# A change to a kernel

A Trainium2 kernel in raw Bass. Each change is traced through the code before it is run; then its result is given, and at the end why.

## The inputs

From the reference program:

~~~python
D_MODEL = 1024
BATCH = 1
SEQ = 512
DEPTH = 2
DEC_BATCH = 8
DEC_SEQ = 8
PAST_LEN = 256
PAGE_SIZE = 128
N_HEADS = 4
HEAD_K = 128
HEAD_V = 128
MIX_W = N_HEADS * HEAD_V
N_BRANCH = 4
CHUNK = 64
CONV_W = 4
GDN_CONV_CH = 3 * MIX_W
DIFF_DK = 64
Q_BLOCK = 128
N_KEYS = 128
N_EXPERTS = N_KEYS * N_KEYS
PEER_HEADS = 8
PEER_DK = 128
PEER_TOPK = 16
PEER_BLOCK = 256
EPS = 1e-6
SPLIT_SIZES = (MIX_W, MIX_W, MIX_W, MIX_W,
               MIX_W, MIX_W, MIX_W, MIX_W,
               GDN_CONV_CH, MIX_W, N_HEADS, N_HEADS,
               N_HEADS * 2 * DIFF_DK, N_HEADS * 2 * DIFF_DK, MIX_W,
               N_BRANCH * D_MODEL)
N_IN = sum(SPLIT_SIZES)
kernel_name = 'hybrid_retention_hgrn2_gdn_diffattn_peer_step'
~~~

The reference program's inputs, by name, type and shape:

~~~text
x_prompt: float32 [1, 512, 1024]
x_sample: float32 [8, 8, 1024]
state_ret: float32 [2, 8, 4, 128, 128]
state_hgrn: float32 [2, 8, 4, 128, 128]
state_gdn: float32 [2, 8, 4, 128, 128]
state_gdn_conv: float32 [2, 8, 3, 1536]
cache_k: float32 [2, 20, 128, 4, 2, 64]
cache_v: float32 [2, 20, 128, 4, 128]
page_table: int32 [8, 2]
norm_mix: float32 [2, 1024]
w_in: float32 [2, 1024, 11784]
ret_norm: float32 [2, 512]
hgrn_lb_logits: float32 [2, 512]
hgrn_norm: float32 [2, 512]
gdn_conv: float32 [2, 4, 1536]
gdn_a_log: float32 [2, 4]
gdn_dt_bias: float32 [2, 4]
gdn_norm: float32 [2, 512]
diff_q_norm: float32 [2, 64]
diff_k_norm: float32 [2, 64]
diff_lambda: float32 [2, 4, 64]
diff_norm: float32 [2, 512]
w_branch: float32 [2, 4, 512, 1024]
w_out: float32 [2, 1024, 1024]
norm_ffn: float32 [2, 1024]
peer_wq: float32 [2, 1024, 2048]
peer_keys: float32 [2, 8, 2, 128, 128]
peer_u: float32 [2, 16384, 1024]
peer_v: float32 [2, 16384, 1024]
~~~

## The kernel

This version passes the check below. Parts that the changes do not touch are left out, as marked.

~~~python
import itertools
from contextlib import ExitStack, contextmanager
import numpy as np
import concourse.bass as bass
from concourse import mybir
F32 = mybir.dt.float32
F32R = mybir.dt.float32r
F16 = mybir.dt.float16
U32 = mybir.dt.uint32
I32 = mybir.dt.int32
ALU = mybir.AluOpType
ACT = mybir.ActivationFunctionType
AX_X = mybir.AxisListType.X
P = 128
D = 1024
KD = D // P
DEPTH = 2
SEQ = 512
DEC_B, DEC_T = 8, 8
NS = DEC_B * DEC_T
N = SEQ + NS
TILES = 5
NP_ = TILES * P
HALF = N // 2
NG = P
ND = N - NG
H = 4
LEVELS = 7
# ... lines 29 to 33 left out
DK = 64
# ... lines 35 to 37 left out
PH_HEADS = 8
TOPK = 16
NKEY = 128
FAR = 1e30
BANK = 512
G_SCALE = 4096.0
C_MSK = 0
C_ONES = C_MSK + (1 + LEVELS) * P
# ... lines 46 to 51 left out
GC_W = C_SELB + 1
# ... lines 53 to 74 left out
L_LI, L_OL = L_LB + 1, L_LB + 2
PL_W = L_OL + 1
# ... lines 77 to 79 left out
def stage(nc, *names, shared=(), closing=()):
    with ExitStack() as ctx:
        sems = {n: ctx.enter_context(nc.semaphore(n)) for n in names}
        sems.update(shared)
        with nc.Block(no_gpsimd_drain=True) as block:
            yield block, sems
        numbers = sorted(sems[n].num for n in names + tuple(closing))
        for i in numbers:
            if i - 1 not in numbers:
                nc.sync.sem_clear(range(i, next(j for j in range(i, i + 256) if j not in numbers)))
        nc.all_engine_barrier(sem_only=True)
def chained(engine, sem):
    count = [0]
    def link(instruction):
        count[0] += 1
        instruction.then_inc(sem, 1)
        engine.wait_ge(sem, count[0])
    return link
def bank(T, b, width=BANK):
    return T.ps[:, b * BANK:b * BANK + width]
def halves(T, b):
    return T.ps[:, b * BANK:(b + 2) * BANK].rearrange("p (a c) -> p a c", a=2)[:, :, 0:HALF]
def two(ap):
    return ap[:, 0:N].rearrange("p (a c) -> p a c", a=2)
# ... lines 104 to 115 left out
def pe_ahead(nc, pe, T, s, slots, u, b, banks=1, first=0, count=KD):
    c, a = divmod(u, 2)
    slot, loads = slots[c]
# ... lines 119 to 124 left out
        last = nc.tensor.matmul(bank(T, b)[:, 0:HALF], T.wr[:, slot, k, :], T.xn[:, k, a * HALF:(a + 1) * HALF],
                                start=(k == 0), stop=(k == KD - 1))
    if first + count == KD:
        last.then_inc(s["ahead"], 1)
def load_tile(sp, T, s, l, h, column, slot, after=0):
# ... lines 130 to 133 left out
    for _ in range(count):
        nc.tensor.matmul(bank(T, b)[:, HALF:BANK], T.ones, T.general[:, 0:BANK - HALF], start=True, stop=True)
def act_take(nc, act, T, s, u, b, dst, func=ACT.Copy, scale=1.0, dst_minus=None):
    cols = slice(u % 2 * HALF, (u % 2 + 1) * HALF)
# ... lines 138 to 140 left out
    nc.scalar.activation(dst[:, cols], bank(T, b)[:, 0:HALF], func, scale=scale).then_inc(s["taken"], 1)
def pe_value_tile(nc, T, t, b):
    for k in range(KD):
        last = nc.tensor.matmul(bank(T, b)[:, 0:2 * P], tile(T.xn[:, k, :], t), T.wtm[:, k, :],
                                start=(k == 0), stop=(k == KD - 1))
    return last
# ... lines 147 to 165 stand in the diff
            sp.dma_start(T.wab, T.d["w_ab"][l]).then_inc(s["ab_in"], 16)
            load_tile(sp, T, s, l, 0, HGRN_W + 1, 3)
            sp.dma_start(T.general[:], T.d["gc"]).then_inc(s["const_in"], 16)
            sp.dma_start(T.hc[:], T.d["hc"][0]).then_inc(s["hc_in"], 16)
            sp.dma_start(T.dc, T.d["dc"]).then_inc(s["hc_in"], 16)
            sp.dma_start(T.pt[0:1, :], T.d["page_table"]).then_inc(s["hc_in"], 16)
            sp.wait_ge(s["ahead"], 4)
            sp.dma_start(T.wtm, T.d["w_tm"][l, 0]).then_inc(s["values_in"], 16)
            load_tile(sp, T, s, l, 0, HGRN_W, 2, after=6)
# ... lines 175 to 180 stand in the diff
                pe.wait_ge(s["squared"], k + 1)
                for a in range(2):
                    last = nc.tensor.matmul(bank(T, a)[:, 0:HALF], T.ones, T.sq[:, k, a * HALF:(a + 1) * HALF],
                                            start=(k == 0), stop=(k == KD - 1))
            last.then_inc(s["summed"], 1)
# ... lines 186 to 193 left out
            pe.wait_ge(s["ab_in"], 16)
# ... lines 195 to 201 left out
            pe.wait_ge(s["values_in"], 16)
            for t in range(TILES):
                pe_value_tile(nc, T, t, 2 + t).then_inc(s["valued"], 1)
                if t == 0:
# ... lines 206 to 208 left out
                    for i in range(TILES):
                        last = nc.tensor.transpose(bank(T, 1)[:, i * 2 * H:(i + 1) * 2 * H], tile(gates, i),
                                                   T.ident[0:2 * H, 0:2 * H])
# ... lines 212 to 222 stand in the diff
            nc.scalar.activation(T.rs, T.rs, ACT.Exp, scale=-0.5).then_inc(s["rooted"], 1)
# ... lines 224 to 228 left out
            for a, b in ((0, 7), (1, 0)):
                act.wait_ge(s["ab_done"], a + 1)
                nc.scalar.copy(gates[:, a * HALF:(a + 1) * HALF], bank(T, b)[0:2 * H, 0:HALF]).then_inc(s["ab_kept"], 1)
            def keep_values(t):
                act.wait_ge(s["valued"], t + 1)
                nc.scalar.copy(T.vt[:, t, 0:2 * P], bank(T, 2 + t)[:, 0:2 * P]).then_inc(s["copied"], 1)
# ... lines 235 to 287 left out
        last = nc.tensor.matmul(T.ps[:, t * P:(t + 1) * P], T.kt[:, t, :], values(t), start=True, stop=True)
# ... lines 289 to 293 left out
        last = nc.tensor.matmul(bank(T, 2 + a), T.kt[0:NS, 4, :],
                                T.vx[0:NS, 4 * a:4 * a + 4, :], start=True, stop=True)
# ... lines 296 to 299 left out
        nc.tensor.matmul(o, values(t), tile(T.sc, t), start=True, stop=(t == 0))
        if t:
            nc.tensor.matmul(o, T.st[:, t, :], tile(q_prompt, t), start=False, stop=True)
    nc.tensor.matmul(bank(T, 5, P), values(4), tile(T.sc, 4), start=True, stop=False)
    for b in range(DEC_B):
        last = nc.tensor.matmul(bank(T, 5)[:, b * DEC_T:(b + 1) * DEC_T], T.s_in[:, b, :],
                                q_sample[:, SEQ + b * DEC_T:SEQ + (b + 1) * DEC_T],
                                start=False, stop=(b == DEC_B - 1))
# ... lines 308 to 334 left out
def act_square(nc, act, T, s):
    act.wait_ge(s["o_ready"], 1)
    nc.scalar.activation(T.wk[:, 1, 0:N], bank(T, 4, N), ACT.Square).then_inc(s["o_squared"], 1)
LOG_EXP = "natural_log_exp_and_others"
def act_root(nc, act, T, s, b=6):
    act.wait_ge(s["o_summed"], 1)
    nc.scalar.activation(T.rs, halves(T, b), ACT.Ln, bias=T.eps, scale=1.0 / P).then_inc(s["o_mean"], 1)
    act.wait_ge(s["o_mean"], 1)
    nc.scalar.activation(T.rs, T.rs, ACT.Exp, scale=-0.5).then_inc(s["o_root"], 1)
def pe_finish(nc, pe, T, s, b=6):
    pe.wait_ge(s["o_squared"], 1)
# ... lines 346 to 352 stand in the diff
        link(nc.vector.tensor_tensor(out, out, gate[:, 0:N], ALU.mult))
# ... lines 354 to 357 left out
def retention_stage(nc, T, l, h, slot, late_slot):
# ... lines 359 to 361 left out
    with stage(nc, *W_SEMS, *AHEAD, "small_in", "late_sum", "late_mean", "late_root", "scored", "turned", "sc_ready", *FINISH, *STATES) as (block, s):
        s["w"] = [s["w0"], s["w1"], s["w2"], s["w3"]]
        @block.sync
        def _(sp):
            load_tile(sp, T, s, l, h, HGRN_W + 2, 0)
            sp.dma_start(T.ph[:], T.d["ph"][l, h]).then_inc(s["small_in"], 16)
            load_tile(sp, T, s, l, h, GDN_W, 1)
            load_sample_state(sp, T, s, l, h, T.d["state_ret"])
            sp_states(sp, T, s, l, h, T.d["ret_prompt"], T.d["ret_sample"])
            sp.wait_ge(s["w1"], 16)
# ... lines 372 to 418 left out
        def _(dve):
            link = chained(dve, s["chain_v"])
            dve_spread_values(nc, T, s, T.vt[0:NS, 4, 0:P])
            dve.wait_ge(s["turned"], 1)
            nc.vector.tensor_tensor(T.kt[:], bank(T, 6, NP_).rearrange("p (t k) -> p t k", t=TILES),
                                    T.hc[:, H_KD:H_KD + TILES].unsqueeze(2).to_broadcast([P, TILES, P]),
                                    ALU.mult).then_inc(s["keys_ready"], 1)
            link(nc.vector.tensor_tensor(qd, q, T.hc[:, H_QD:H_QD + NP_], ALU.mult))
# ... lines 427 to 433 stand in the diff
            dve_sample_states(nc, dve, T, s, link, T.hc[:, H_G8:H_G8 + DEC_B])
            dve.wait_ge(s["small_in"], 16)
            dve_finish(nc, dve, T, s, link, T.ph[:, Q_RN:Q_RN + 1], slot, g)
def history(ap):
    return ap[:, SEQ + 3:SEQ + 3 + DEC_B * (DEC_T + 3)].rearrange("p (s t) -> p s t", s=DEC_B)
def act_take_gdn(nc, act, T, s, u, b):
# ... lines 440 to 445 left out
    if a == 0:
        nc.scalar.copy(xp[:, 3:3 + HALF], bank(T, b)[:, 0:HALF]).then_inc(s["taken"], 1)
# ... lines 448 to 464 left out
        def _(sp):
            load_tile(sp, T, s, l, h, GDN_W + 1, 0)
            load_tile(sp, T, s, l, h, GDN_W + 2, 2)
            load_tile(sp, T, s, l, h, GDN_W + 3, 3)
            load_sample_state(sp, T, s, l, h, T.d["state_hgrn"])
            for c in range(3):
                sp.dma_start(history(T.conv[c])[:, :, 0:3], T.d["conv_in"][l, h, c]).then_inc(s["hist_in"], 16)
            load_tile(sp, T, s, l, h, ATT_W, 1, after=2)
            sp_states(sp, T, s, l, h, T.d["hgrn_prompt"], T.d["hgrn_sample"])
            sp.wait_ge(s["hist_in"], 48)
            sp.wait_ge(s["w1"], 16)
# ... lines 476 to 583 left out
def gdn_stage(nc, T, l, h, slot, more):
# ... lines 585 to 588 left out
    sq = (w(6), w(5))
# ... lines 590 to 607 left out
    with stage(nc, *W_SEMS, *AHEAD, *names, *FINISH, *STATES) as (block, s):
# ... lines 609 to 615 left out
        def _(sp):
            load_tile(sp, T, s, l, h, ATT_W + 1, 0)
            load_tile(sp, T, s, l, h, ATT_W + 2, 2)
            if more:
                load_tile(sp, T, s, l, h + 1, RET_W, 3)
            load_sample_state(sp, T, s, l, h, T.d["state_gdn"])
            for c in range(3):
                sp.dma_start(T.d["conv_prompt"][l, h, c], xp[c][:, SEQ:SEQ + 3]).then_inc(s["conv_out"], 16)
                sp.dma_start(T.d["conv_sample"][l, h, c], hist(c)[:, :, DEC_T:DEC_T + 3]).then_inc(s["conv_out"], 16)
            if more:
                sp.wait_ge(s["ahead"], 4)
                sp.dma_start(T.wtm, T.d["w_tm"][l, h + 1]).then_inc(s["values_in"], 16)
                load_tile(sp, T, s, l, h + 1, RET_W + 1, 2, after=7)
                load_tile(sp, T, s, l, h + 1, RET_W + 2, 3, after=9)
                sp.wait_ge(s["values_in"], 16)
            sp.wait_ge(s["conv_out"], 96)
            sp_states(sp, T, s, l, h, T.d["gdn_prompt"], T.d["gdn_sample"])
# ... lines 633 to 874 left out
        def _(dve):
# ... lines 876 to 923 left out
            part = lambda r, n: nc.vector.tensor_tensor(tiled(boff[r % 2], n), tiled(bmat, n), spread(1 + r, n), ALU.mult
# ... lines 925 to 993 left out
    sq = [w(2), w(3)]
# ... lines 995 to 1011 left out
        def _(sp):
            for i in range(DEC_B * PAGES):
                page = sp.value_load(T.pt[0:1, i:i + 1], min_val=0, max_val=N_PHYS - 1)
                sp.dma_start(kv[:, i], T.d["cache_kv"][l, page, h]).then_inc(s["kv_in"], 16)
            if more:
                load_tile(sp, T, s, l, h + 1, HGRN_W, 2)
                load_tile(sp, T, s, l, h + 1, HGRN_W + 1, 3)
                sp.dma_start(T.hc[:], T.d["hc"][h + 1]).then_inc(s["hc_in"], 16)
            sp.dma_start(T.d["v_prompt"][l, h].rearrange("(t p) d -> p t d", p=P),
                         T.vt[:, 0:4, 2 * P:3 * P]).then_inc(s["v_out"], 16)
            sp.dma_start(T.d["v_sample"][l, h], T.vt[0:NS, 4, 2 * P:3 * P]).then_inc(s["v_out"], 16)
            sp.wait_ge(s["qk_ready"], 2)
            sp.dma_start(T.d["k_out"][l, h], k[:, 0:N]).then_inc(s["k_out"], 16)
            sp.wait_ge(s["k_out"], 16)
            sp.wait_ge(s["v_out"], 32)
            if more:
                sp.wait_ge(s["w2"], 16)
                sp.wait_ge(s["w3"], 16)
                sp.wait_ge(s["hc_in"], 16)
# ... lines 1031 to 1244 left out
def merge_stage(nc, T, l):
    KB = KD + 4
    with stage(nc, "w_even", "w_odd", "x_high", "x_low", "b_high", "b_low", "high", "low", "gated", "w_free",
# ... lines 1248 to 1250 left out
        def _(sp):
            sp.dma_start(T.wm[0], T.d["w_merge"][l, 0, 0]).then_inc(w_in[0], 16)
            sp.wait_ge(s["b_low"], 3)
            sp.dma_start(T.wm[1], T.d["w_merge"][l, 0, 1]).then_inc(w_in[1], 16)
            def tiles(m, last):
                for b in range(4):
                    if b < 2 or not last:
                        sp.wait_ge(s["low"], 4 * m + b + 1)
                        sp.dma_start(T.wm[b % 2], T.d["w_merge"][l, m + (b + 2) // 4, (b + 2) % 4]
                                     ).then_inc(w_in[b % 2], 16)
            with sp.Fori(0, KD - 1) as m:
                tiles(m, False)
            tiles(KD - 1, True)
        @block.tensor
        def _(pe):
            def product(bank_at, i, rows, first, high, low):
                for a in range(2):
                    cols = slice(a * HALF, (a + 1) * HALF)
# ... lines 1269 to 1285 left out
        def _(act):
            act.sem_inc(s["w_free"], 2)
            nc.scalar.preload_act_table(ACT.Sigmoid)
            def high(n, i, loads):
                act.wait_ge(w_in[i], 16 * loads)
                act.wait_ge(s["w_free"], n + 1)
                nc.scalar.copy(T.wmh[:, i], T.wm[i]).then_inc(s["high"], 1)
            for k in range(KD):
                nc.scalar.copy(T.xh[:, k, :], T.xn[:, k, 0:N]).then_inc(s["x_high"], 1)
# ... lines 1295 to 1301 stand in the diff
                for b in range(4):
# ... lines 1303 to 1311 left out
        def _(dve):
# ... lines 1313 to 1317 left out
            for k in range(KD):
                dve.wait_ge(s["x_high"], k + 1)
                nc.vector.tensor_tensor(T.xl[:, k, :], T.xn[:, k, 0:N], T.xh[:, k, :].bitcast(F32), ALU.subtract
                                        ).then_inc(s["x_low"], 1)
                if k == 3:
# ... lines 1323 to 1329 stand in the diff
            def tiles(m, last):
                for b in range(4):
# ... lines 1332 to 1337 left out
                    else:
# ... lines 1339 to 1343 left out
                        nc.vector.tensor_tensor(out, T.ma, T.sg[i], ALU.add).then_inc(s["added"], 1)
# ... lines 1345 to 1349 left out
def out_stage(nc, T, l):
    with stage(nc, "w_even", "w_odd", "x_in", "m_high", "m_low", "high", "low", "produced", "added", "squared", "summed",
# ... lines 1352 to 1354 left out
        def _(sp):
            for n in range(KD):
                if n >= 2:
# ... lines 1358 to 1368 stand in the diff
            def total(k):
                pe.wait_ge(s["squared"], k + 1)
# ... lines 1371 to 1373 left out
                last.then_inc(s["summed"], 1)
            for n in range(KD):
# ... lines 1376 to 1378 left out
                for a in range(2):
                    cols = slice(a * HALF, (a + 1) * HALF)
# ... lines 1381 to 1422 left out
        def _(dve):
# ... lines 1424 to 1435 left out
            for n in range(KD):
                dve.wait_ge(s["produced"], n + 3)
                row = two(T.h[:, n, :])
# ... lines 1439 to 1449 left out
CH = 32
CHUNKS = ND // CH
GT = 8
BEATS = CH // GT
WRING = 4
LEAD = 3
# ... lines 1456 to 1461 left out
SLOTS = PH_HEADS * TOPK
# ... lines 1463 to 1472 left out
ROWS = 2 * TILES * TOPK
# ... lines 1474 to 1489 left out
def lookup_stage(nc, T, l):
# ... lines 1491 to 1493 left out
    with stage(nc, "raw0", "raw1", "raw2", "raw3", "keys_in", "high", "low", "used", "drained", "scored", "kept",
# ... lines 1495 to 1498 left out
               shared=T.bridge) as (block, s):
        raw_in = (s["raw0"], s["raw1"], s["raw2"], s["raw3"])
        g_out = (s["g0"], s["g1"], s["g2"], s["g3"])
        w_out = (s["w_even"], s["w_odd"])
# ... lines 1503 to 1526 left out
        def _(sp):
# ... lines 1528 to 1548 left out
            def beats(cc, last):
                for i in range(2):
                    for b in range(BEATS):
                        k = 8 * cc + BEATS * i + b
                        slot = (b + LEAD) % WRING
                        sp.wait_ge(s["low"], TILES_STATIC + k + LEAD + 1)
                        sp.dma_start(T.raw[:, slot], T.d["u"][l, U_STATIC + k + LEAD + WRING]
                                     ).then_inc(raw_in[slot], 16)
# ... lines 1557 to 1562 left out
                                         ).then_inc(g_out[3], 16)
                    if last and i:
# ... lines 1565 to 1571 stand in the diff
            for t in range(U_TAIL):
                n = TILES_STATIC + BEATS_ALL + t
# ... lines 1574 to 1583 left out
                done = s["g_tail"] if r >= NKEY - 4 else g_out[r % 4]
                sp.dma_start(T.d["gd"][r // 4, :, r % 4], T.go[:, r % 4]).then_inc(done, 16)
# ... lines 1586 to 1592 stand in the diff
                    for row in range(4):
                        sp.wait_ge(g_out[row], 32)
# ... lines 1595 to 1685 left out
        def _(act):
            act.sem_inc(s["drained"], 2)
            act.sem_inc(s["kept"], 2)
            act.sem_inc(s["evicted"], 2)
# ... lines 1690 to 1696 left out
            def keep(j):
# ... lines 1698 to 1728 left out
            def beats(cc):
                for i in range(2):
                    for b in range(BEATS):
# ... lines 1732 to 1737 left out
                        nc.scalar.activation(T.go[:, b], bank(T, 2 * (b % 2), ND), ACT.Gelu).then_inc(s["drained"], 1)
                        if b == 0:
                            act.wait_ge(w_out[i], 16 * cc + 16)
# ... lines 1741 to 1747 stand in the diff
            act.sem_inc(w_out[1], 16)
            act.wait_ge(s["dotted"], EARLY_DOTS)
# ... lines 1750 to 1770 left out
        def _(dve):
            dve.sem_inc(s["summed"], 1)
# ... lines 1773 to 1818 left out
            def best(values, idx, scores, n, plan):
                rows = range(scores.shape[1])
# ... lines 1821 to 1842 left out
            def pair_sums():
                side = T.t1.rearrange("p (t z) a -> p t z a", z=2)
# ... lines 1845 to 1886 left out
            for h in range(PH_HEADS):
# ... lines 1888 to 1902 left out
                cols = slice(h * TOPK, (h + 1) * TOPK)
# ... lines 1904 to 1910 left out
            rows = [P, TILES * PH_HEADS, TOPK]
# ... lines 1912 to 1943 left out
                nc.vector.tensor_tensor(T.oh[:, o, 2], T.eq2[:, o], one(3), ALU.mult).then_inc(s["rows"], 1)
# ... lines 1945 to 1967 left out
            for t in range(U_TAIL):
# ... lines 1969 to 1979 left out
                if t == 4:
                    dve.wait_ge(s["early_g"], 16)
                    dve.wait_ge(s["early_w"], 16)
                    rows, factors = weights(T, 0)
                    nc.vector.tensor_tensor(rows, rows, factors, ALU.mult).then_inc(s["weighed"], 1)
                if t == 6:
                    dve.wait_ge(s["a_high"], 1)
# ... lines 1987 to 1990 left out
            late = slice(SLOTS - TAIL_DOTS, SLOTS)
# ... lines 1992 to 2001 stand in the diff
        rows_in = (s["u0"], s["u1"], s["u2"], s["u3"])
        @block.gpsimd
        def _(pool):
            table = T.d["v"].rearrange("l e p d -> (l e p) d")
            for j in range(SLOTS):
                if j >= GRING:
                    pool.wait_ge(s["blended"], j - GRING + 1)
                gather_rows(nc, T, table, j, T.gt[j % GRING]).then_inc(rows_in[j % GRING], 16)
            for b in range(GRING):
                pool.wait_ge(rows_in[b], 16 * SLOTS // GRING)
            pool.dma_reset()
        @block.sync
        def _(sp):
            def steps(p, first, last):
                for x in range(BLOCK):
                    if not last:
# ... lines 2018 to 2024 stand in the diff
                        sp.wait_ge(s["a_low"], BLOCK * p + 4 * part + 4)
                        sp.dma_start(T.gb[part], T.d["gd"][2 * p + part + 2]).then_inc(g_in[part], 16)
                        sp.dma_start(T.wb[part], T.d["wd"][2 * p + part + 2]).then_inc(w_in[part], 16)
            for x in range(WRING, BLOCK):
                sp.dma_start(T.vr[x], T.d["v"][l, x]).then_inc(v_in[x], 16)
            steps(0, True, False)
# ... lines 2031 to 2048 stand in the diff
                            out, coef = bank(T, m, ND), gp[:, r % BLOCK, 0:ND]
# ... lines 2050 to 2052 left out
                        last = nc.tensor.matmul(out, vp[:, r % 4, m * P:(m + 1) * P], coef,
                                                start=(r == 0 and vp is T.vh and gp is T.xh),
# ... lines 2055 to 2069 stand in the diff
            act.sem_inc(s["v_high"], LEAD)
            def a_high(p, x):
                nc.scalar.copy(T.xh[:, x, 0:ND], T.gb[x // 4][:, x % 4]).then_inc(s["a_high"], 1)
# ... lines 2073 to 2092 left out
        def _(dve):
# ... lines 2094 to 2100 left out
            def weigh(p, part, loads):
# ... lines 2102 to 2104 left out
                rows, factors = weights(T, part)
                nc.vector.tensor_tensor(rows, rows, factors, ALU.mult).then_inc(s["weighed"], 1)
# ... lines 2107 to 2109 left out
                    nc.vector.tensor_scalar(T.acc, T.gt[x], T.gact[:, 0:1], None, ALU.mult).then_inc(s["blended"], 1)
# ... lines 2111 to 2117 left out
            def steps(p, first, last):
                for x in range(BLOCK):
# ... lines 2120 to 2124 left out
                    if not last or y < BLOCK:
                        dve.wait_ge(s["v_high"], BLOCK * p + y + 1)
                        nc.vector.tensor_tensor(T.vl[:, y % 4], T.vr[y % BLOCK], T.vh[:, y % 4].bitcast(F32),
                                                ALU.subtract).then_inc(s["v_low"], 1)
# ... lines 2129 to 2133 left out
            steps(BLOCKS - 1, False, True)
# ... lines 2135 to 2147 stand in the diff
    with ExitStack() as keep:
        def sb(ctx, name, shape, dt=F32, side=None):
            return ctx.enter_context(nc.sbuf_tensor(name, shape, dt, side=side))
        T.ps = keep.enter_context(nc.psum_tensor("ps", [P, 8 * BANK], F32))
# ... lines 2152 to 2168 stand in the diff
            with ExitStack() as ctx:
                T.xn = sb(ctx, "xn", [P, KD, NP_])
# ... lines 2171 to 2177 stand in the diff
                    row = lambda i: T.pr[:, i, :]
                    T.hgrn = [row(0), row(1), row(2), row(3)]
# ... lines 2180 to 2191 left out
                    T.cols = sb(sub, "cols", [P, 40])
# ... lines 2193 to 2205 left out
                    T.wr = sb(sub, "wr", [P, 4, KD, P])
# ... lines 2207 to 2215 stand in the diff
                    T.dc = sb(sub, "dc", [P, DC_W])[:]
# ... lines 2217 to 2219 left out
                parts = sb(layer, "parts", [P, 2 * KD, N], F32R, side="right")
# ... lines 2221 to 2227 stand in the diff
                    T.brh = sb(merging, "brh", [P, 16, N], F32R, side="right")
                    T.brl = sb(merging, "brl", [P, 16, N], F32R, side="right")
# ... lines 2230 to 2235 left out
                T.wm = sb(ctx, "wo", [P, 2, KD, P])
                T.wmh = sb(ctx, "woh", [P, 2, KD, P], F32R)
# ... lines 2238 to 2253 stand in the diff
                third = sb(peer, "third", [P, 2 * 2 * NP_])
                T.keys = first.rearrange("p (j c) -> p j c", c=P)
                T.eq = second[:, 0:2 * NP_].bitcast(F16)
                T.xdup = second[:, 0:D].rearrange("p (k a n) -> p k a n", k=KD, a=2)
                T.qt = [second[:, (2 + i) * NP_:(3 + i) * NP_] for i in range(2)]
                T.scr = third.rearrange("p (h t z k) -> p h t z k", h=2, t=TILES, z=2)
                T.gt = [third[:, 0:D], third[:, D:2 * D], second[:, 0:D], second[:, D:2 * D]]
                wb0 = sb(peer, "wb0", [P, CHUNKS, 4, CH])
                T.xrow = sb(peer, "xrow", [P, D])[:]
# ... lines 2263 to 2284 stand in the diff
                    T.i1f = sb(ctx, "i1f", [P, 2 * TILES, TOPK], F16)[:]
                    T.posu = sb(ctx, "posu", [P, TILES, TOPK], U32)[:]
                    T.lev = sb(ctx, "lev", [P, TILES, TOPK], U32)[:]
# ... lines 2288 to 2293 left out
                    T.found = sb(ctx, "found", [P, 3, TILES, P])
                    T.spare = sb(ctx, "spare", [P, 1])[:]
# ... lines 2296 to 2307 stand in the diff
    key, qry = p[:, None], p[None, :]
    gc = np.zeros((P, GC_W), f)
# ... lines 2310 to 2355 left out
    layer = np.zeros((DEPTH, 3), f)
    for l in range(DEPTH):
        li = 0.8 - 0.6 * np.exp(-0.3 * l)
        layer[l] = (float(l > 0), li, 1.0 - li)
    return gc, dc, hc.astype(f), layer
def lay_out(i):
    c = np.ascontiguousarray
    i = {k: np.asarray(v) for k, v in i.items()}
    gc, dc, hc, layer = constants()
# ... lines 2365 to 2375 left out
    cols = (rq, rk, rg, hq, hf, hg, gq, gk, gv, gg, dq, dk, dv)
# ... lines 2377 to 2418 left out
def kernel(**inputs):
# ... lines 2420 to 2424 left out
    for name, a in arrays.items():
# ... lines 2426 to 2432 stand in the diff
    r = _run(nc, [{f"in_{n}": a for n, a in arrays.items()}], core_ids=[0])
# ... lines 2434 to 2445 left out
~~~

## The check

Each version is built for the chip and then run in the instruction-level simulator with its race detector on. The run must end, and the outputs must be finite and agree with the reference within bounds. A version can fail by a data race, a semaphore race, a deadlock, NaN or inf, wrong values, a read of memory that it has not written, or a refusal by the build. The simulator fills memory that was never written with NaN and refuses most reads of bytes that still belong to an earlier tile.

## Change 1, to the kernel above

~~~diff
--- before.py
+++ after.py
@@ -147,19 +147,18 @@
 RET_W, HGRN_W, GDN_W, ATT_W = 0, 3, 6, 10
 AHEAD = ("ahead", "taken")
 W_SEMS = ("w0", "w1", "w2", "w3")
+Y_PARTS = 4
+def y_rows(i):
+    return slice(2 * i, 2 * i + 2)
 def entry_stage(nc, T, l):
-    names = ("x0", "x1", "x2", "x3", "pl_in", "ab_in", "const_in", "hc_in", "values_in", "squared", "summed", "scaled",
+    names = ("pl_in", "ab_in", "const_in", "hc_in", "values_in", "squared", "summed", "scaled",
              "rooted", "normed", "zeroed", "lam_ready", "exp_done", "al_done", "ab_done", "ab_kept", "ab_turned",
              "a_ready", "a_abs", "sp_exp", "sp_in", "sp_ln", "b_done", "valued", "copied", "chain_v")
     gates = T.sq[0:2 * H].rearrange("p k n -> p (k n)")[:, 0:NP_]
-    with stage(nc, *W_SEMS, *AHEAD, *names) as (block, s):
+    with stage(nc, *W_SEMS, *AHEAD, *names, shared=T.kept, closing=T.kept) as (block, s):
         s["w"] = [s["w0"], s["w1"], s["w2"], s["w3"]]
-        x_in = (s["x0"], s["x1"], s["x2"], s["x3"])
         @block.sync
         def _(sp):
-            for i in range(4):
-                sp.dma_start(T.h[:, 2 * i:2 * i + 2, :], T.d["xs"][2 * i:2 * i + 2].rearrange("m p n -> p m n")
-                             ).then_inc(x_in[i], 16)
             sp.dma_start(T.pl[:], T.d["pl"][l]).then_inc(s["pl_in"], 16)
             for c in range(3):
                 load_tile(sp, T, s, l, 0, RET_W + c, c)
@@ -175,6 +174,7 @@
             sp.wait_ge(s["hc_in"], 48)
             sp.wait_ge(s["w3"], 16)
             sp.wait_ge(s["w2"], 32)
+            sp.wait_ge(s["y_out"], 16 * Y_PARTS)
         @block.tensor
         def _(pe):
             for k in range(KD):
@@ -212,11 +212,9 @@
                     last.then_inc(s["ab_turned"], 1)
         @block.scalar
         def _(act):
+            for k in range(KD):
+                nc.scalar.activation(T.sq[:, k, :], T.h[:, k, :], ACT.Square).then_inc(s["squared"], 1)
             nc.scalar.preload_act_table_set(LOG_EXP)
-            for k in range(KD):
-                if k % 2 == 0:
-                    act.wait_ge(x_in[k // 2], 16)
-                nc.scalar.activation(T.sq[:, k, :], T.h[:, k, :], ACT.Square).then_inc(s["squared"], 1)
             act.wait_ge(s["summed"], 1)
             nc.scalar.activation(T.rs, halves(T, 0), ACT.Ln, bias=T.eps, scale=1.0 / D).then_inc(s["scaled"], 1)
             act.wait_ge(s["scaled"], 1)
@@ -346,7 +344,7 @@
     wide_product(nc, T, b, lambda k: T.ones, lambda k: T.wk[:, 1, :], 1).then_inc(s["o_summed"], 1)
 def dve_finish(nc, dve, T, s, link, gain, slot, gate):
     dve.wait_ge(s["o_root"], 1)
-    out = T.br[:, slot, :].rearrange("p a n -> p (a n)")
+    out = T.br[slot]
     link(nc.vector.scalar_tensor_tensor(out=two(out), in0=two(bank(T, 4, N)), scalar=gain, in1=T.rs,
                                         op0=ALU.mult, op1=ALU.mult))
     if gate is not None:
@@ -427,7 +425,7 @@
             nc.vector.tensor_tensor(T.sc, bank(T, 4, NP_), T.hc[:, H_RM:H_RM + NP_], ALU.mult).then_inc(s["sc_ready"], 1)
             if late_slot is not None:
                 dve.wait_ge(s["late_root"], 1)
-                link(nc.vector.scalar_tensor_tensor(out=two(T.br[:, late_slot, :].rearrange("p a n -> p (a n)")),
+                link(nc.vector.scalar_tensor_tensor(out=two(T.br[late_slot]),
                                                     in0=two(T.late), scalar=T.cols[:, 8:9], in1=T.rs,
                                                     op0=ALU.mult, op1=ALU.mult))
             dve_prompt_states(nc, dve, T, s, link, T.hc[:, H_GT:H_GT + TILES])
@@ -1295,7 +1293,7 @@
                 if k == 3:
                     high(0, 0, 1)
             for r in range(16):
-                nc.scalar.copy(T.brh[:, r, :], T.br[:, r, :]).then_inc(s["b_high"], 1)
+                nc.scalar.copy(T.brh[:, r, :], T.br[r]).then_inc(s["b_high"], 1)
                 if r == 11:
                     high(1, 1, 1)
             def tiles(m, last):
@@ -1323,7 +1321,7 @@
                     low(0, 0)
             for r in range(16):
                 dve.wait_ge(s["b_high"], r + 1)
-                nc.vector.tensor_tensor(T.brl[:, r, :], T.br[:, r, :], T.brh[:, r, :].bitcast(F32), ALU.subtract
+                nc.vector.tensor_tensor(T.brl[:, r, :], T.br[r], T.brh[:, r, :].bitcast(F32), ALU.subtract
                                         ).then_inc(s["b_low"], 1)
                 if r == 11:
                     low(1, 1)
@@ -1358,11 +1356,11 @@
                     sp.wait_ge(s["low"], n - 1)
                 sp.dma_start(T.wm[:, n % 2], T.d["w_out"][l, n]).then_inc(w_in[n % 2], 16)
                 if n == 1:
-                    sp.dma_start(T.h, T.d["xs"].rearrange("m p n -> p m n")).then_inc(s["x_in"], 16)
+                    sp.dma_start(T.h, T.d["y"].rearrange("m p n -> p m n")).then_inc(s["x_in"], 16)
             for n in range(WRING):
                 sp.dma_start(T.raw[:, n], T.d["w_query"][l, n]).then_inc(s["next_in"], 16)
             sp.wait_ge(s["added"], KD + 2)
-            sp.dma_start(T.d["xs"].rearrange("m p n -> p m n"), T.h).then_inc(s["x_out"], 16)
+            sp.dma_start(T.d["y"].rearrange("m p n -> p m n"), T.h).then_inc(s["x_out"], 16)
             sp.wait_ge(s["next_in"], 16 * WRING)
         @block.tensor
         def _(pe):
@@ -1565,7 +1563,7 @@
                         continue
                     sp.wait_ge(s["evicted"], BEATS * (2 * cc + i) + BEATS + 2)
                     sp.dma_start(T.d["wd"][:, :, 2 * cc + i].rearrange("b p r n -> p b (r n)"),
-                                 T.wt[:, i].rearrange("p (b r) n -> p b (r n)", r=4)).then_inc(w_out[i], 16)
+                                 T.wt[i].rearrange("p (b r) n -> p b (r n)", r=4)).then_inc(w_out[i], 16)
             with sp.Fori(0, LOOPS - 1) as cc:
                 beats(cc, False)
             beats(LOOPS - 1, True)
@@ -1586,7 +1584,7 @@
                 if t == 0:
                     sp.wait_ge(s["evicted"], BEATS_ALL + 2)
                     sp.dma_start(T.d["wd"][:, :, CHUNKS - 1].rearrange("b p r n -> p b (r n)"),
-                                 T.wt[:, 1].rearrange("p (b r) n -> p b (r n)", r=4)).then_inc(w_out[1], 16)
+                                 T.wt[1].rearrange("p (b r) n -> p b (r n)", r=4)).then_inc(w_out[1], 16)
                 if t == 1:
                     for i in range(2):
                         sp.wait_ge(w_out[i], 16 * LOOPS + 16)
@@ -1741,7 +1739,7 @@
                         act.wait_ge(s["summed"], k + 2)
                         for z in range(2):
                             cols = slice(GT * b + 4 * z, GT * b + 4 * z + 4)
-                            half = nc.scalar.copy(T.wt[:, i, :, cols].rearrange("p e n -> p n e"),
+                            half = nc.scalar.copy(T.wt[i][:, :, cols].rearrange("p e n -> p n e"),
                                                   bank(T, 4 + 2 * (b % 2) + z).rearrange("p (t e) -> p t e", t=4))
                         half.then_inc(s["evicted"], 1)
             act.sem_inc(w_out[0], 16)
@@ -1992,10 +1990,11 @@
             link(nc.vector.tensor_tensor(T.gact[:, late], T.gact[:, late], T.gw[:, late], ALU.mult))
 def weights(T, part):
     return T.gb[part].rearrange("p r (c n) -> p r c n", n=CH), T.wb[part].rearrange("p c r n -> p r c n")
+JOIN_AT = 3
 def value_stage(nc, T, l):
-    with stage(nc, "h_in", "h_out", "w0", "w1", "g0", "g1", "v0", "v1", "v2", "v3", "v4", "v5", "v6", "v7", "weighed", "a_high",
+    with stage(nc, "h_in", "w0", "w1", "g0", "g1", "v0", "v1", "v2", "v3", "v4", "v5", "v6", "v7", "weighed", "a_high",
                "a_low", "v_high", "v_low", "v_used", "u0", "u1", "u2", "u3", "blended", "finished", "joined", "evicted",
-               shared=T.bridge, closing=T.bridge) as (block, s):
+               shared=T.bridge | T.kept, closing=T.bridge) as (block, s):
         w_in = (s["w0"], s["w1"])
         g_in = (s["g0"], s["g1"])
         v_in = (s["v0"], s["v1"], s["v2"], s["v3"], s["v4"], s["v5"], s["v6"], s["v7"])
@@ -2018,7 +2017,7 @@
                         sp.wait_ge(s["v_low"], BLOCK * p + x + 1)
                         sp.dma_start(T.vr[x], T.d["v"][l, BLOCK * p + x + BLOCK]).then_inc(v_in[x], 16)
                     if first and x == 2:
-                        sp.dma_start(T.h[:], T.d["xs"].rearrange("m p n -> p m n")).then_inc(s["h_in"], 16)
+                        sp.dma_start(T.h, T.d["y"].rearrange("m p n -> p m n")).then_inc(s["h_in"], 16)
                         sp.wait_ge(s["g_tail"], 64)
                     if not last and x in (1, 5):
                         part = x // 4
@@ -2031,18 +2030,23 @@
             with sp.Fori(1, BLOCKS - 1) as p:
                 steps(p, False, False)
             steps(BLOCKS - 1, False, True)
-            sp.wait_ge(s["evicted"], KD + 1)
-            for g in range(2):
-                rows = slice(4 * g, 4 * g + 4)
-                sp.dma_start(T.d["xs"][rows].rearrange("m p n -> p m n"), T.h[:, rows]).then_inc(s["h_out"], 16)
-                sp.dma_start(T.d["y"][rows].rearrange("m p n -> p m n"), T.h[:, rows]).then_inc(s["h_out"], 16)
-            sp.wait_ge(s["h_out"], 64)
+            for i in range(Y_PARTS):
+                sp.wait_ge(s["evicted"], max(JOIN_AT + 2, 2 * i + 3))
+                sp.dma_start(T.d["y"][y_rows(i)].rearrange("m p n -> p m n"), T.h[:, y_rows(i)]
+                             ).then_inc(s["y_out"], 16)
         @block.tensor
         def _(pe):
+            def join(out, m, a):
+                return nc.tensor.matmul(out, T.acc[:, m * P:(m + 1) * P], T.ident[:, (1 - a) * NS:(2 - a) * NS],
+                                        start=(a == 1), stop=(a == 1))
             for r in range(NKEY):
                 pe.wait_ge(s["v_low"], r + 1)
                 pe.wait_ge(s["a_low"], r + 1)
                 ends = r == NKEY - 1
+                if ends:
+                    pe.wait_ge(s["blended"], SLOTS)
+                    for m in range(KD):
+                        join(bank(T, m)[:, ND:SEQ], m, 0)
                 for m in range(KD):
                     for vp, gp in ((T.vh, T.xh), (T.vh, T.xl), (T.vl, T.xh)):
                         if r:
@@ -2055,15 +2059,13 @@
                                                 stop=(ends and vp is T.vl))
                     if ends:
                         last.then_inc(s["finished"], 1)
+                    if ends and m == JOIN_AT:
+                        pe.wait_ge(s["evicted"], 1)
+                        for row in range(KD):
+                            last = join(bank(T, 0)[:, row * NS:(row + 1) * NS], row, 1)
+                        last.then_inc(s["joined"], 1)
                 if not ends:
                     last.then_inc(s["v_used"], 1)
-            pe.wait_ge(s["blended"], SLOTS)
-            pe.wait_ge(s["evicted"], 2)
-            for m in range(KD):
-                for a in range(2):
-                    last = nc.tensor.matmul(T.ps[:, m * NG + a * NS:m * NG + (a + 1) * NS], T.acc[:, m * P:(m + 1) * P],
-                                            T.ident[:, (1 - a) * NS:(2 - a) * NS], start=True, stop=True)
-            last.then_inc(s["joined"], 1)
         @block.scalar
         def _(act):
             act.sem_inc(s["a_high"], 1)
@@ -2135,13 +2137,14 @@
             dve.wait_ge(s["h_in"], 16)
             for m in range(KD):
                 dve.wait_ge(s["finished"], m + 1)
-                nc.vector.scalar_tensor_tensor(out=T.h[:, m, 0:ND], in0=bank(T, m, ND), scalar=1.0 / G_SCALE,
-                                               in1=T.h[:, m, 0:ND], op0=ALU.mult, op1=ALU.add
+                nc.vector.scalar_tensor_tensor(out=T.h[:, m, 0:SEQ], in0=bank(T, m), scalar=1.0 / G_SCALE,
+                                               in1=T.h[:, m, 0:SEQ], op0=ALU.mult, op1=ALU.add
                                                ).then_inc(s["evicted"], 1)
-            dve.wait_ge(s["joined"], 1)
-            nc.vector.scalar_tensor_tensor(out=T.h[:, :, ND:N], in0=T.ps[:, 0:KD * NG].rearrange("p (m n) -> p m n", m=KD),
-                                           scalar=1.0 / G_SCALE, in1=T.h[:, :, ND:N], op0=ALU.mult, op1=ALU.add
-                                           ).then_inc(s["evicted"], 1)
+                if m == JOIN_AT:
+                    dve.wait_ge(s["joined"], 1)
+                    nc.vector.scalar_tensor_tensor(out=T.h[:, :, SEQ:N], in0=bank(T, 0).rearrange("p (m n) -> p m n", m=KD),
+                                                   scalar=1.0 / G_SCALE, in1=T.h[:, :, SEQ:N], op0=ALU.mult, op1=ALU.add
+                                                   ).then_inc(s["evicted"], 1)
 def program(nc, d):
     T = Memory()
     T.d = d
@@ -2152,17 +2155,24 @@
         core = sb(keep, "core", [P, 2, P])
         T.ident, T.ones = core[:, 0, :], core[:, 1, :]
         T.eps = sb(keep, "eps", [P, 1])[:]
-        with stage(nc, "x_in", "filled") as (block, s):
+        hold = sb(keep, "hold", [P, KD * N])
+        T.h = hold.rearrange("p (k n) -> p k n", k=KD)
+        T.kept = {"y_out": keep.enter_context(nc.semaphore("y_out"))}
+        with stage(nc, "x_in", "filled", shared=T.kept) as (block, s):
             @block.vector
             def _(dve):
                 nc.vector.memset(T.eps, EPS).then_inc(s["filled"], 1)
                 dve.wait_ge(s["filled"], 1)
             @block.sync
             def _(sp):
-                sp.dma_start(d["xs"], d["x"]).then_inc(s["x_in"], 16)
+                sp.dma_start(T.ones, d["gc"][:, C_ONES:C_ONES + P]).then_inc(s["x_in"], 16)
                 sp.dma_start(T.ident, d["gc"][:, C_MSK:C_MSK + P]).then_inc(s["x_in"], 16)
-                sp.dma_start(T.ones, d["gc"][:, C_ONES:C_ONES + P]).then_inc(s["x_in"], 16)
-                sp.wait_ge(s["x_in"], 48)
+                for i in range(Y_PARTS):
+                    sp.dma_start(T.h[:, y_rows(i)], d["x"][y_rows(i)].rearrange("m p n -> p m n")
+                                 ).then_inc(s["x_in"], 16)
+                for i in range(Y_PARTS):
+                    sp.dma_start(d["y"][y_rows(i)], d["x"][y_rows(i)]).then_inc(s["y_out"], 16)
+                sp.wait_ge(s["x_in"], 32 + 16 * Y_PARTS)
         with nc.Fori(0, DEPTH) as l, ExitStack() as layer:
             T.bridge = {n: layer.enter_context(nc.semaphore(n)) for n in ("g_tail", "x_out")}
             T.pl = sb(layer, "pl", [P, PL_W])
@@ -2171,7 +2181,8 @@
                 rs = sb(ctx, "rs", [P, N])
                 T.rs = two(rs[:])
                 before_out = ctx.enter_context(ExitStack())
-                T.br = sb(before_out, "br", [P, 16, N])
+                br = sb(before_out, "br", [P, 8, N])
+                T.br = [T.h[:, i, :] for i in range(KD)] + [br[:, i, :] for i in range(8)]
                 with ExitStack() as sub:
                     T.general = sb(sub, "gc", [P, GC_W])
                     T.pr = sb(sub, "pr", [P, 9, NP_])
@@ -2207,9 +2218,8 @@
                     T.wk = sb(sub, "wk", [P, 20, NP_])
                     flat = T.wk.rearrange("p a b -> p (a b)")
                     T.wtm = T.wr.rearrange("p a k c -> p (a k c)")[:, 0:KD * 2 * P].rearrange("p (k c) -> p k c", k=KD)
-                    T.h = flat[:, 0:KD * N].rearrange("p (k n) -> p k n", k=KD)
-                    T.sq = flat[:, KD * N:2 * KD * N].rearrange("p (k n) -> p k n", k=KD)
-                    T.wab = flat[:, 2 * KD * N:2 * KD * N + 8 * KD].rearrange("p (k c) -> p k c", k=KD)
+                    T.sq = flat[:, 0:KD * N].rearrange("p (k n) -> p k n", k=KD)
+                    T.wab = flat[:, KD * N:KD * N + 8 * KD].rearrange("p (k c) -> p k c", k=KD)
                     T.sc = T.wk[:, 0, :]
                     T.masked = flat[:, 18 * NP_:18 * NP_ + 8 * P]
                     T.vx = sb(sub, "vx", [P, DEC_B, P])
@@ -2221,7 +2231,7 @@
                 T.xh, T.xl = parts[:, 0:KD, :], parts[:, KD:2 * KD, :]
                 with ExitStack() as merging:
                     wm = sb(merging, "wm", [P, 12, P])
-                    early = T.br[:, 0:3, :].rearrange("p a n -> p (a n)")[:, 0:12 * P]
+                    early = hold[:, 0:12 * P]
                     T.wm = (wm[:], early.rearrange("p (k c) -> p k c", k=12))
                     T.wmh = sb(merging, "wmh", [P, 2, 12, P], F32R)
                     T.wml = sb(merging, "wml", [P, 2, 12, P], F32R)
@@ -2238,16 +2248,16 @@
                 T.wml = sb(ctx, "wol", [P, 2, KD, P], F32R)
                 T.mth = sb(ctx, "mth", [P, KD, N], F32R)
                 T.mtl = sb(ctx, "mtl", [P, KD, N], F32R)
-                T.wt = sb(layer, "wt", [P, 2, NKEY, CH], side="right")
+                spent = sb(layer, "wt0", [P, NKEY * CH], side="right")
                 T.raw = sb(layer, "raw", [P, WRING, KD, P], side="right")
                 splits = sb(layer, "splits", [P, 2, WRING, KD, P], F32R, side="right")
                 T.wh, T.wl = splits[:, 0], splits[:, 1]
-                later = T.wt.rearrange("p a e n -> p (a e n)")
-                T.h = later[:, 0:KD * N].rearrange("p (k n) -> p k n", k=KD)
-                T.rsn = later[:, KD * N:(KD + 1) * N]
-                T.sq = T.scaled = later[:, (KD + 1) * N:(KD + 5) * N].rearrange("p (k n) -> p k n", k=4)
+                T.rsn = spent[:, 0:N]
+                T.sq = T.scaled = spent[:, N:5 * N].rearrange("p (k n) -> p k n", k=4)
                 out_stage(nc, T, l)
             with ExitStack() as peer:
+                wt1 = sb(peer, "wt1", [P, NKEY * CH])
+                T.wt = [w.rearrange("p (e n) -> p e n", e=NKEY) for w in (spent, wt1)]
                 T.go = sb(peer, "go", [P, 4, ND])
                 first = sb(peer, "first", [P, 2 * PH_HEADS * P])
                 second = sb(peer, "second", [P, 2 * 2 * NP_])
@@ -2263,22 +2273,21 @@
                 T.gidx = sb(peer, "gidx", [P, P], U32)[:]
                 T.gact = sb(peer, "gact", [P, SLOTS])[:]
                 T.gw = sb(peer, "gw", [P, SLOTS])[:]
-                spent = T.wt.rearrange("p a e n -> p (a e n)")
                 T.ge = [spent[:, i * D:(i + 1) * D] for i in range(GRING)]
                 T.gb = [first[:, 0:4 * ND].rearrange("p (r n) -> p r n", r=4),
                         spent[:, 0:4 * ND].rearrange("p (r n) -> p r n", r=4)]
                 T.wb = [wb0[:], spent[:, 4 * ND:8 * ND].rearrange("p (c r n) -> p c r n", c=CHUNKS, r=4)]
-                T.acc = spent[:, 8 * ND:8 * ND + D]
+                T.acc = wt1[:, 0:D]
                 T.vr = T.raw.rearrange("p x k c -> p x (k c)")
                 T.vh, T.vl = (w.rearrange("p x k c -> p x (k c)") for w in (T.wh, T.wl))
                 with ExitStack() as ctx:
                     T.ix = sb(ctx, "ix", [P, 4, ND], F16)
-                    T.idxf = sb(ctx, "idxf", [P, P])[:]
+                    T.idxf = hold[:, 34 * P:35 * P]
                     T.base = sb(ctx, "base", [P, 1])[:]
-                    T.ck = sb(ctx, "ck", [P, 2, 4, CH], F16)
                     T.iota_x = sb(ctx, "iota_x", [P, P, 2], F16)
-                    T.eq2 = sb(ctx, "eq2", [P, 2, GT // 2, P, 2], F16)
-                    T.oh = sb(ctx, "oh", [P, 2, 3, GT // 2, P, 2], F16)
+                    T.oh = hold[:, 0:24 * P].bitcast(F16).rearrange("p (o z q n r) -> p o z q n r", o=2, z=3, q=GT // 2, r=2)
+                    T.eq2 = hold[:, 24 * P:32 * P].bitcast(F16).rearrange("p (o q n r) -> p o q n r", o=2, q=GT // 2, r=2)
+                    T.ck = hold[:, 32 * P:34 * P].bitcast(F16)[:, 0:8 * CH].rearrange("p (i z n) -> p i z n", i=2, z=4)
                     T.iota = sb(ctx, "iota", [P, P])
                     T.t1 = sb(ctx, "t1", [P, 2 * TILES, TOPK])[:]
                     T.i1u = sb(ctx, "i1u", [P, 2 * TILES, TOPK], U32)[:]
@@ -2296,12 +2305,15 @@
                     T.gs = sb(ctx, "gs", [P, TILES * PH_HEADS])[:]
                     lookup_stage(nc, T, l)
                 with ExitStack() as ctx:
-                    T.h = sb(ctx, "h3", [P, KD, N])
                     more = sb(ctx, "more", [P, BLOCK - WRING, D])
                     T.vr = [T.vr[:, i] for i in range(WRING)] + [more[:, i] for i in range(BLOCK - WRING)]
                     value_stage(nc, T, l)
+        with stage(nc, shared=T.kept, closing=T.kept) as (block, s):
+            @block.sync
+            def _(sp):
+                sp.wait_ge(s["y_out"], 16 * Y_PARTS)
 def br_slot(b, h):
-    return bass.ds(4 * b + h, 1)
+    return 4 * b + h
 def constants():
     f = np.float32
     p = np.arange(P)
@@ -2426,7 +2438,6 @@
         d[name] = nc.dram_tensor(f"in_{name}", a.shape, mybir.dt.from_np(a.dtype), kind="ExternalInput").ap()
     for name, shape in _OUTS.items():
         d[name] = nc.dram_tensor(f"out_{name}", shape, F32, kind="ExternalOutput").ap()
-    d["xs"] = nc.dram_tensor("residual", (KD, P, N), F32, kind="Internal").ap()
     d["wd"] = nc.dram_tensor("coefficients", (HALVES, P, CHUNKS, 4, CH), F32, kind="Internal").ap()
     d["gd"] = nc.dram_tensor("activated", (HALVES, P, 4, ND), F32, kind="Internal").ap()
     program(nc, d)
~~~

### Trace

1. The hunks, in order.
- entry_stage: the loads of `T.h` and `x0..x3` go; `y_out` is shared and in `closing`; SP ends on `wait_ge(y_out, 64)`; the squares run unwaited, before the table preload.
- dve_finish, retention, merge: `T.br[:, r, :]` becomes list entry `T.br[r]`.
- out_stage: residual load and store move from `xs` to `y`.
- lookup_stage: `T.wt[:, i]` becomes `T.wt[i]`.
- value_stage: `h_out` goes; reload from `y`; four stores on `y_out`; joins into banks 0-7 columns 448:512, then bank 0; evictions widen to 0:512.
- program: `hold` [128, 4608] fp32, `y_out`, new first-stage DMAs; `T.br` rows 0-7 in `hold`; `T.sq`, `T.wab` shift down; `early`, `idxf`, `oh`, `eq2`, `ck` in `hold`; `wt` splits into `spent` and `wt1`; `T.acc` in `wt1`; `h3` goes; a final stage waits on `y_out`; `br_slot` returns `4*b+h`; `xs` goes.

2. Constants: N = 576, ND = 448, SEQ = 512, NS = 64, CH = 32, `spent` = 4096 words.

3. Is `T.h` written before the unwaited squares? Layer 0: `x_in` gets 2·16 + 4·16 = 96, and SP waits for `32 + 16 * Y_PARTS` = 96 before the barrier. Layer 1: DVE writes `T.h` in value_stage; SP's last wait, `evicted` >= 9, covers all nine writes before that stage's barrier. The removed block carried only the `x_in` waits, and both layers are covered without them.

4. Can `y_out` be cleared or met early? The first stage adds 64 unwaited. Entry waits 64, the block ends, `closing=T.kept` iterates the key `"y_out"` (`tuple(closing)`) and SP clears it. value_stage adds 64 and closes only `T.bridge`. Layer 1 entry waits 64 and clears; the last value_stage adds 64 and the final stage waits and clears. Every wait is for the full count of four DMAs, which the Trainium skill, DMA: Bandwidth & Descriptors, gives as the only value meaning all data landed; its warning about partial counts on a shared semaphore does not apply. In the final `stage(nc, ...)`, `names` is `()` and `numbers` has one entry.

5. Do the in-flight stores of `T.h` meet a writer? They cross the barrier into layer 1 entry. The squares only read `T.h`. `T.br` rows 0-7 overwrite `hold` from retention_stage on, after entry's `y_out` wait and barrier. `T.sq`, `gates` and `T.wab` stay in `wk`, which no longer holds `T.h`. Whether entry writes into `T.br` lies in lines left out.

6. DRAM `y`. out_stage reads it after entry's wait. It stores to `y` after `added` >= 10, as it did to `xs`. value_stage reloads `y`, and its stores follow `evicted`, which follows `dve.wait_ge(s["h_in"], 16)`, so the load is complete first.

7. out_stage's store reads `T.h`, which is now `hold`. The printed SP code issues it with `then_inc(s["x_out"], 16)` and then waits only on `next_in`, so it is in flight when lookup_stage starts. `x_out` is a bridge semaphore. Before the change the store's source was `wt[0:4608]`, and the first party to overwrite it was likely a gather into `T.ge` (words 0:4096), with ACT's copy into `T.wt[:, i]` later, behind `act.wait_ge(w_out[i], 16 * cc + 16)`. After the change the source bytes are `T.oh` (words 0:3072), `T.eq2` (3072:4096), `T.ck` (4096:4352) and `T.idxf` (4352:4480), all inside 4608. DVE writes them, for example `tensor_tensor(T.oh[:, o, 2], T.eq2[:, o], ...)`. Is that write ordered after the store? The diff adds no wait on `x_out` and touches lookup_stage only at `T.wt` indices. The printed increments of `w_out` are ACT's own `sem_inc`, placed after `def beats` and before `wait_ge(s["dotted"], EARLY_DOTS)`. The wait on `x_out` is in lines left out. The printed lines show neither an ordering nor its absence; this stays the open suspicion.

8. A possible chain: the `oh` writes need top-k indices over `range(PH_HEADS)`, which need query tiles beyond the `WRING` = 4 preloaded ones; those come from SP on `raw_in`. If SP waits on `x_out` before them, the chain orders the writes. That position is also left out.

9. `hold` in value_stage: the reload of `T.h` follows lookup's barrier, so `oh`, `eq2`, `ck`, `idxf` are dead. `T.acc` = `wt1[:, 0:1024]`: the last chunk store uses `T.wt[1]`, and SP waits `w_out[i]` >= `16 * LOOPS + 16` at t == 1. Writes to `T.acc` printed are in value_stage. `T.ge` takes four rows (`rows_in` has four), 4096 words, exactly `spent`; `T.wb[1]` ends at 8·448 = 3584; `T.sq` ends at 2880. `T.ge` and `T.wt[0]` aliased the same words before. `T.oh` is 6144 fp16 = 2·3·4·128·2, `T.eq2` 2048 = 2·4·128·2, `T.ck` 256 = 2·4·32; all fit.

10. Merge: `early` = `hold[:, 0:1536]` covers `T.br[0..2]`, loaded after `b_low` >= 3, which follows `b_high` per row. `br_slot` gives 0-15 if `h` is a Python integer; the head loop is left out, though `if more:` and `if late_slot is not None` treat it as static.

11. The a = 0 joins have `start=False` into columns 448:512. At r = 0 the `start=True` matmul on each bank clears the bits. The Trainium skill, PSUM — Partial Sum Buffer, states that this clears the whole bank on the quadrants written, and that a later matmul without the flag overwrites where the bit is clear. All 128 partitions are written, so the join overwrites, provided r = 1..126 stay in `bank(T, m, ND)`; the r = 0 output line is left out, and if it covers those columns the join adds onto it. The joins leave the open groups' bits intact. `ident[:, 64:128]` goes to tokens 448:512 and `ident[:, 0:64]` to 512:576, matching the old a = 0, 1. They sit behind `blended` >= 128.

12. The a = 1 joins write bank 0, rows 0..7 at columns 0:64 ... 448:512, each `start=True, stop=True`; nothing accumulates, and data survives a bit clear. They wait `evicted` >= 1, the eviction of bank 0. Meanwhile DVE reads banks 1-3; later PE writes banks 4-7, each read after `finished`. DVE reads bank 0 again after `joined`. No bank is shared in time.

13. Deadlock? PE waits `evicted` 1, which needs `finished` 1, already issued. DVE waits `joined` after m = 3. `blended` 128 is now needed before r = 127; DVE raises it inside `steps`, with no printed wait on `finished` or on `v_used` 128.

14. Store waits: `evicted` counts m0..m3 as 1-4, the join eviction 5, m4..m7 as 6-9. Waits are max(5,3) = 5, 5, 7, 9. Rows 0-3 need 5, rows 4-5 need 7, rows 6-7 need 9. One engine raises the count in order, on disjoint columns; all match.

15. Space per partition. `hold` adds 18432 B, `br` drops 18432 B in the mixing phase. In merging the same balance holds. Lookup: `wt` stays 32768 B in total, `hold` adds 18432 B, and 12288 + 4096 + 512 + 512 = 17408 B leave: 1024 B net. value_stage trades `h3` for `hold`. The full total cannot be formed.

16. No printed line yields a certain fault. Semaphore counts, PSUM flags and bank ordering close in steps 3, 4 and 11-14. The riskiest new access is DVE's write of `T.oh`/`T.eq2`/`T.ck` over the source of out_stage's store; a closing line would be the wait on `x_out`, which is not printed, so a data race remains possible. The next riskiest, the stores crossing into entry, is closed by `sp.wait_ge(s["y_out"], 16 * Y_PARTS)`. The forecast is a pass, with a race as the main alternative.

Verdict before the run: it passes the check (chance of passing: 57 in 100).

### Result

The version passed the check.

## Why change 1 passed

A near version read memory that it had not written, or went out of bounds:

~~~text
RuntimeError: Attempt to read data for sbuf tensor br (id: 13) accessed memory that's potentially conflicting with
  - x0 (line 2153, 
~~~

From that version to this one (the hunks that bear on the fault; 11 others are left out):

~~~diff
--- before.py
+++ after.py
@@ -2156,9 +2156,8 @@
         T.ident, T.ones = core[:, 0, :], core[:, 1, :]
         T.eps = sb(keep, "eps", [P, 1])[:]
+        hold = sb(keep, "hold", [P, KD * N])
+        T.h = hold.rearrange("p (k n) -> p k n", k=KD)
         T.kept = {"y_out": keep.enter_context(nc.semaphore("y_out"))}
-        begin = ExitStack()
-        sb(begin, "room", [P, PL_W + KD * NP_ + N])
-        T.h = sb(begin, "x0", [P, KD, N])
-        with begin, stage(nc, "x_in", "filled", shared=T.kept) as (block, s):
+        with stage(nc, "x_in", "filled", shared=T.kept) as (block, s):
             @block.vector
             def _(dve):
@@ -2183,5 +2182,6 @@
                 T.rs = two(rs[:])
                 before_out = ctx.enter_context(ExitStack())
-                T.br = sb(before_out, "br", [P, 16, N])
+                br = sb(before_out, "br", [P, 8, N])
+                T.br = [T.h[:, i, :] for i in range(KD)] + [br[:, i, :] for i in range(8)]
                 with ExitStack() as sub:
                     T.general = sb(sub, "gc", [P, GC_W])
@@ -2219,5 +2219,4 @@
                     flat = T.wk.rearrange("p a b -> p (a b)")
                     T.wtm = T.wr.rearrange("p a k c -> p (a k c)")[:, 0:KD * 2 * P].rearrange("p (k c) -> p k c", k=KD)
-                    T.h = T.br[:, 0:KD, :]
                     T.sq = flat[:, 0:KD * N].rearrange("p (k n) -> p k n", k=KD)
                     T.wab = flat[:, KD * N:KD * N + 8 * KD].rearrange("p (k c) -> p k c", k=KD)
@@ -2250,19 +2249,16 @@
                 T.mth = sb(ctx, "mth", [P, KD, N], F32R)
                 T.mtl = sb(ctx, "mtl", [P, KD, N], F32R)
-                T.wt = sb(layer, "wt", [P, 2, NKEY, CH], side="right")
+                spent = sb(layer, "wt0", [P, NKEY * CH], side="right")
                 T.raw = sb(layer, "raw", [P, WRING, KD, P], side="right")
                 splits = sb(layer, "splits", [P, 2, WRING, KD, P], F32R, side="right")
                 T.wh, T.wl = splits[:, 0], splits[:, 1]
-                later = T.wt.rearrange("p a e n -> p (a e n)")
-                T.h = later[:, 0:KD * N].rearrange("p (k n) -> p k n", k=KD)
-                T.rsn = later[:, KD * N:(KD + 1) * N]
-                T.sq = T.scaled = later[:, (KD + 1) * N:(KD + 5) * N].rearrange("p (k n) -> p k n", k=4)
+                T.rsn = spent[:, 0:N]
+                T.sq = T.scaled = spent[:, N:5 * N].rearrange("p (k n) -> p k n", k=4)
                 out_stage(nc, T, l)
             with ExitStack() as peer:
+                wt1 = sb(peer, "wt1", [P, NKEY * CH])
+                T.wt = [w.rearrange("p (e n) -> p e n", e=NKEY) for w in (spent, wt1)]
                 T.go = sb(peer, "go", [P, 4, ND])
                 first = sb(peer, "first", [P, 2 * PH_HEADS * P])
-                wb0 = sb(peer, "wb0", [P, CHUNKS, 4, CH])
-                sb(peer, "level", [P, (KD * NP_ + N) - (4 * ND + 2 * PH_HEADS * P + CHUNKS * 4 * CH)])
-                hold = sb(peer, "hold", [P, KD * N])
                 second = sb(peer, "second", [P, 2 * 2 * NP_])
                 third = sb(peer, "third", [P, 2 * 2 * NP_])
@@ -2310,5 +2306,4 @@
                     lookup_stage(nc, T, l)
                 with ExitStack() as ctx:
-                    T.h = hold.rearrange("p (k n) -> p k n", k=KD)
                     more = sb(ctx, "more", [P, BLOCK - WRING, D])
                     T.vr = [T.vr[:, i] for i in range(WRING)] + [more[:, i] for i in range(BLOCK - WRING)]
~~~

The residual now stays in SBUF from one stage to the next, and entry_stage's `activation(T.sq[:, k, :], T.h[:, k, :], ACT.Square)` reads it with no load of its own. This holds because `hold = sb(keep, "hold", [P, KD * N])` lives for the whole program. The first stage's DMAs, value_stage's writes and that read all go through this one tensor. `br` shrinks to 8 rows, and `T.br` rows 0-7 are views of `T.h`. `sp.wait_ge(s["x_in"], 32 + 16 * Y_PARTS)`, which is 96, and the stage barrier order the first load before the read.

The near version loaded the input into `x0`, placed behind a pad `room` of `PL_W + KD * NP_ + N` words, evidently to land where `br` would later sit. It freed `x0` and then read through `T.h = T.br[:, 0:KD, :]`. Nothing had written those bytes as `br`. The message names that pair, a read of `br` conflicting with `x0`; the reader is likely the first Square.

The rule comes from the message: the simulator refuses most reads of bytes that still belong to an earlier tensor, even at a matching address. The pad `level` repeated the device, `hold` under `br`, for layer 1; the run stopped before that. On a chip: not run.

The trace in hindsight. Step 3 decided it: `T.h` is written and ordered before the unwaited squares. It never stated that writer and reader share the one tensor `hold`, the point on which the near version failed.

Step 7 is false twice. "`T.ck` (4096:4352)": 256 fp16 values occupy words 4096:4224. "The printed increments of `w_out` are ACT's own `sem_inc`": SP's `wd` stores also carry `then_inc(w_out[i], 16)`.

Steps 5, 7, 8, 9 (the value of `GRING`), 10, 11 and 13 rested on left-out lines, and step 7's "first party to overwrite it" was a guess. The pass settles, for the simulator only, the `x_out` race, the values that the a = 0 joins leave (not which columns r = 0 writes) and the deadlock question; the static head index and the SBUF total are settled by the build.

To carry over. When a change drops a reload and leaves data in SBUF across stages, check that the writer and the first reader use views of one tensor that stays allocated over both. Most reads of the old data through a new tensor padded onto the same address are refused by the simulator.
